# A change to a kernel

A Trainium2 kernel in Tile. Each change is traced through the code before it is run; then its result is given, and at the end why.

## The inputs

From the reference program:

~~~python
D_MODEL = 2048
BATCH = 1
SEQ = 512
DEPTH = 1
DEC_BATCH = 8
DEC_SEQ = 8
PAST_LEN = 4096
PAGE_SIZE = 128
N_META = 16
D_A = 1536
LRU_BLOCK = 128
N_LRU_BLOCKS = D_A // LRU_BLOCK
CONV_A = 4
LRU_C = 8.0
D_B = 1024
N_SC_GROUPS = 8
CONV_B = 3
D_MIX = D_A + D_B
D_IN = 2 * D_A + 3 * D_B
D_FF = 3 * D_MODEL
CONV_F = 3
EPS = 1e-6
kernel_name = "hymba_rglru_shortconv_convffn_step"
_first_inputs = setup_inputs
_narrow_inputs = setup_inputs
~~~

The reference program's inputs, by name, type and shape:

~~~text
x_prompt: float32 [1, 512, 2048]
x_sample: float32 [8, 8, 2048]
state_lru_h: float32 [1, 8, 1536]
state_lru_conv: float32 [1, 8, 3, 1536]
state_sconv: float32 [1, 8, 2, 1024]
state_ffn_conv: float32 [1, 8, 2, 6144]
meta_tokens: float32 [16, 2048]
g_mix: float32 [1, 2048]
w_in: float32 [1, 2048, 6144]
conv_a_w: float32 [1, 4, 1536]
conv_a_b: float32 [1, 1536]
w_gate_a: float32 [1, 12, 128, 128]
b_gate_a: float32 [1, 1536]
w_gate_x: float32 [1, 12, 128, 128]
b_gate_x: float32 [1, 1536]
lru_lambda: float32 [1, 1536]
conv_b_w: float32 [1, 3, 1024]
g_out_a: float32 [1, 1536]
g_out_b: float32 [1, 1024]
w_o: float32 [1, 2560, 2048]
g_ffn: float32 [1, 2048]
w_up: float32 [1, 2048, 12288]
conv_f_w: float32 [1, 3, 6144]
conv_f_b: float32 [1, 6144]
w_down: float32 [1, 6144, 2048]
g_final: float32 [2048]
~~~

## The kernel

This version passes the check below.

~~~python
from contextlib import ExitStack
import concourse.bass as bass
import concourse.tile as tile
from concourse import mybir
from concourse._compat import with_exitstack
F32 = mybir.dt.float32
F32R = mybir.dt.float32r
AF = mybir.ActivationFunctionType
ALU = mybir.AluOpType
P = 128
EPS = 1e-6
NM, NP, DB, DS = 16, 512, 8, 8
T = NM + NP + DB * DS
TP = NM + NP
KD = 16
NA, NB, NF = 12, 8, 48
T0 = 12
T1 = 16
NTM = T - T0
NTF = T - T1
_CSTS = [("g_mix", KD), ("caw", NA * 4), ("cab", NA), ("bga", NA), ("bgx", NA), ("lam", NA),
         ("cbw", NB * 3), ("go", NA + NB), ("gf", KD), ("cfw", NF * 3), ("cfb", NF),
         ("gz", KD), ("sh", NA * 8), ("src", NA * 24), ("ssc", NB * 16)]
CO = {}
_o = 0
for _n, _w in _CSTS:
    CO[_n] = (_o, _w)
    _o += _w
NCST = _o
SO = {}
_o = 0
for _n, _w in [("h", NA * 9), ("rc", NA * 27), ("sc", NB * 18)]:
    SO[_n] = (_o, _w)
    _o += _w
NST = _o
SEQ = ["A", "B", "A", "B", "A"] * 4
OCH = [4, 4, 4, 4, 3, 1]
DCH = [4] * 11 + [1, 3]
FIRST = 3
HALVES = [(0, 288), (288, 576)]
GATE_K = (11, 13)
def program():
    prog = []
    blocks = []
    na = nb = 0
    for s in SEQ:
        if s == "A":
            blocks.append(("A", na))
            na += 1
        else:
            blocks.append(("B", nb))
            nb += 1
    def ft_steps(job, col, src):
        return [((src, k, col), job, k, k == KD - 1) for k in range(KD)]
    def mixer_jobs(b):
        kind, n = b
        if kind == "A":
            return [ft_steps(("xa", n), n, "w_in"), ft_steps(("ga", n), NA + n, "w_in")]
        return [ft_steps((nm, n), 2 * NA + o + n, "w_in")
                for nm, o in (("gc", NB), ("vb", 2 * NB), ("gb", 0))]
    def gate_steps(n):
        return [(("w_gate_a", n, 0), ("gr", n), 0, True), (("w_gate_x", n, 0), ("gi", n), 0, True)]
    def with_gates(steps, n):
        ga, gx = gate_steps(n)
        return steps[:GATE_K[0]] + [ga] + steps[GATE_K[0]:GATE_K[1]] + [gx] + steps[GATE_K[1]:]
    def interleave(jobs):
        out = []
        for q in range(4):
            for j in jobs:
                out += j[4 * q:4 * q + 4]
        return out
    bounds = []
    e = 0
    for c in OCH:
        bounds.append((e, e + c))
        e += c
    nxt = 0
    def ochunk(c):
        a, z = bounds[c]
        out = []
        for f in range(KD):
            for j in range(a, z):
                kind, n = blocks[j]
                row = n if kind == "A" else NA + n
                out.append((("w_o", row, f), ("o", c, f), j, j == z - 1, j == a))
        return out
    jobs = []
    for b in blocks:
        js = mixer_jobs(b)
        if b[0] == "A" and b[1] > 0:
            js[1] = with_gates(js[1], b[1])
        jobs.append(js)
    first = jobs[0] + jobs[1]
    head, rest = first[:FIRST], first[FIRST:]
    prog += interleave(head)
    rest[0] = gate_steps(0) + rest[0]
    for j in rest:
        prog += j
    for i in range(2, len(blocks)):
        for j in jobs[i]:
            prog += j
        while nxt < len(OCH) - 1 and bounds[nxt][1] <= i:
            prog += ochunk(nxt)
            nxt += 1
    while nxt < len(OCH):
        prog += ochunk(nxt)
        nxt += 1
    bounds_f = []
    e = 0
    for c in DCH:
        bounds_f.append((e, e + c))
        e += c
    def dchunk(c, half=None):
        a, z = bounds_f[c]
        out = []
        for f in range(KD):
            for j in range(a, z):
                out.append((("w_down", j, f), ("d", c, f, half), j, j == z - 1, j == a))
        return out
    nxt = 0
    fj = []
    for n in range(NF):
        fj.append(ft_steps(("fg", n), n, "w_up"))
        fj.append(ft_steps(("fv", n), NF + n, "w_up"))
    prog += interleave(fj[:FIRST])
    fj[FIRST - 1] = None
    for i in range(FIRST, 2 * NF):
        prog += fj[i]
        if i % 2:
            while nxt < len(DCH) - 1 and bounds_f[nxt][1] <= i // 2:
                prog += dchunk(nxt)
                nxt += 1
    while nxt < len(DCH) - 1:
        prog += dchunk(nxt)
        nxt += 1
    for h in range(len(HALVES)):
        prog += dchunk(nxt, h)
    return prog
PROG = program()
RAW = 8
SPL = 4
NU = -(-len(PROG) // RAW)
@with_exitstack
def step_kernel(ctx: ExitStack, tc: tile.TileContext, w: bass.AP, x: bass.AP, cst: bass.AP,
                sfc: bass.AP,
                out: bass.AP, st: bass.AP, fst: bass.AP):
    nc = tc.nc
    pool = lambda n, b, **k: ctx.enter_context(tc.tile_pool(name=n, bufs=b, **k))
    one = pool("one", 1)
    raw_p = pool("raw", 2)
    spl_p = pool("spl", 5)
    ks_p = pool("ks", 5)
    wk = pool("wk", 1)
    ps_p = pool("ps", 3, space=bass.MemoryType.PSUM)
    aux_p = pool("aux", 1, space=bass.MemoryType.PSUM)
    C = one.tile([P, NCST], F32, name="C")
    S = one.tile([P, NST], F32, name="S")
    def cs(n):
        o, wd = CO[n]
        return C[:, o:o + wd]
    def cv(n, i, per=1):
        o, _ = CO[n]
        return C[:, o + i * per:o + (i + 1) * per]
    def ss(n, i, per):
        o, _ = SO[n]
        return S[:, o + i * per:o + (i + 1) * per]
    x1 = [one.tile([P, T], F32, name=f"x1_{k}") for k in range(KD)]
    ones = one.tile([P, P], F32, name="ones")
    epst = one.tile([P, 1], F32, name="epst")
    rstd = one.tile([P, T], F32, name="rstd")
    rsq = one.tile([P, T], F32, name="rsq")
    sp4 = one.tile([P, NA], F32, name="sp4")
    xh, xl = [None] * KD, [None] * KD
    V, A, G = nc.vector, nc.scalar, nc.gpsimd
    def tt(o, a, b, op, e=None):
        (e or V).tensor_tensor(out=o, in0=a, in1=b, op=op)
    def stt(o, a, s, b, op0, op1):
        V.scalar_tensor_tensor(out=o, in0=a, scalar=s, in1=b, op0=op0, op1=op1)
    def ts(o, a, s1, s2, op0, op1=None):
        if op1 is None:
            V.tensor_scalar(out=o, in0=a, scalar1=s1, scalar2=None, op0=op0)
        else:
            V.tensor_scalar(out=o, in0=a, scalar1=s1, scalar2=s2, op0=op0, op1=op1)
    def act(o, a, f, **k):
        A.activation(out=o, in_=a, func=f, **k)
    M, AD, SU = ALU.mult, ALU.add, ALU.subtract
    def smp(t, o, per):
        return t[:, o:o + DB * per].rearrange("p (b s) -> p b s", b=DB)
    raws, spls = {}, {}
    state = {"raw": 0, "spl": 0}
    def load_raw():
        u = state["raw"]
        t = raw_p.tile([P, RAW, P], F32, tag="raw", name="raw")
        if u < 6:
            for h in range(2):
                nc.sync.dma_start(out=t[:, 4 * h:4 * h + 4], in_=w[u, :, 4 * h:4 * h + 4])
        else:
            nc.sync.dma_start(out=t, in_=w[u])
        raws[u] = t
        state["raw"] += 1
    def split_next():
        q = state["spl"]
        u, h = divmod(q, RAW // SPL)
        while state["raw"] <= u:
            load_raw()
        src = raws[u][:, SPL * h:SPL * h + SPL]
        if h == RAW // SPL - 1:
            del raws[u]
        hi = spl_p.tile([P, SPL, P], F32R, tag="wh", name="wh")
        lo = spl_p.tile([P, SPL, P], F32R, tag="wl", name="wl")
        act(hi, src, AF.Copy)
        tt(lo, src, hi.bitcast(F32), SU)
        spls[q] = (hi, lo)
        state["spl"] += 1
    NQ = -(-len(PROG) // SPL)
    def weight(i, ahead):
        q = i // SPL
        while state["spl"] <= min(q + ahead, NQ - 1):
            split_next()
        for o in [o for o in spls if o < q]:
            del spls[o]
        hi, lo = spls[q]
        return hi[:, i % SPL, :], lo[:, i % SPL, :]
    def load_x(k):
        nc.scalar.dma_start(out=x1[k], in_=x[:, k, :])
    def split_x(k, c0, g):
        n = T - c0
        xh[k] = one.tile([P, T], F32R, tag=f"xh{k}", name=f"xh{k}")
        xl[k] = one.tile([P, T], F32R, tag=f"xl{k}", name=f"xl{k}")
        s = cv(g, k)
        act(xh[k][:, 0:n], x1[k][:, c0:T], AF.Copy, scale=s)
        stt(xl[k][:, 0:n], x1[k][:, c0:T], s, xh[k][:, 0:n].bitcast(F32), M, SU)
    ssq = {}
    def square_x(k, c0):
        n = T - c0
        if k == 0:
            ssq["t"] = wk.tile([P, 624], F32, tag="w9", name="ssq", bufs=1)
            act(ssq["t"][:, 0:n], x1[k][:, c0:T], AF.Square)
        else:
            sq = wk.tile([P, T], F32, tag="sq", name="sq", bufs=2)
            act(sq[:, 0:n], x1[k][:, c0:T], AF.Square)
            tt(ssq["t"][:, 0:n], ssq["t"][:, 0:n], sq[:, 0:n], AD, G)
    def col_sums(src, n):
        a = aux_p.tile([P, 2, 512], F32, tag="aux", name="aux")
        m = n // 2
        for h in range(2):
            nc.tensor.matmul(a[:, h, 0:m], ones, src[:, h * m:(h + 1) * m], start=True, stop=True)
        return a[:, :, 0:m]
    def row_norm(n):
        a = col_sums(ssq["t"][:, 0:n], n)
        m = n // 2
        d = rsq[:, 0:n].rearrange("p (h m) -> p h m", h=2)
        ts(d, a, 1.0 / (KD * P), EPS, M, AD)
        V.reciprocal(out=rsq[:, 0:n], in_=rsq[:, 0:n])
        act(rstd[:, 0:n], rsq[:, 0:n], AF.Sqrt)
    def decay():
        sm = lambda n: one.tile([P, NA], F32, tag=n, name=n)
        y, e, s, s2, p = sm("dy"), sm("de"), sm("dsx"), sm("ds2"), sm("dp")
        lam = cs("lam")
        ts(y, lam, -1.0, None, M)
        tt(y, lam, y, ALU.max)
        act(e, y, AF.Tanh, scale=1.0 / 32)
        ts(s, e, 1.0, None, AD)
        V.reciprocal(out=s, in_=s)
        ts(e, e, -1.0, 1.0, M, AD)
        tt(e, e, s, M)
        for _ in range(4):
            tt(e, e, e, M)
        ts(s, e, 2.0, None, AD)
        V.reciprocal(out=s, in_=s)
        tt(s, s, e, M)
        tt(s2, s, s, M)
        ts(p, s2, 1.0 / 15, 1.0 / 13, M, AD)
        for j in (11, 9, 7, 5, 3, 1):
            tt(p, p, s2, M)
            ts(p, p, 1.0 / j, None, AD)
        tt(p, p, s, M)
        ts(y, lam, -1.0, 0.0, M, ALU.max)
        ts(y, y, 4.0, None, M)
        stt(sp4, p, 8.0, y, M, AD)
    live = {}
    ks = {}
    def prompt_even(ps, n):
        return ps[:, :, 0:n // 2]
    def group_norm(y, j, g):
        sq = wk.tile([P, T], F32, tag="sq", name="sq", bufs=2)
        act(sq[:, 0:NTM], y[:, 0:NTM], AF.Square)
        a = col_sums(sq[:, 0:NTM], NTM)
        act(sq[:, 0:NTM].rearrange("p (h m) -> p h m", h=2), a, AF.Sqrt, scale=1.0 / P, bias=epst)
        V.reciprocal(out=sq[:, 0:NTM], in_=sq[:, 0:NTM])
        stt(y[:, 0:NTM], y[:, 0:NTM], cv("go", g), sq[:, 0:NTM], M, M)
        hi = ks_p.tile([P, NTM], F32R, tag="kh", name="kh")
        lo = ks_p.tile([P, NTM], F32R, tag="kl", name="kl")
        act(hi, y[:, 0:NTM], AF.Copy)
        tt(lo, y[:, 0:NTM], hi.bitcast(F32), SU)
        ks[j] = (hi, lo)
    XW = 3 + TP + DB * 11
    CW = TP + DB * 11
    def done_xa(n, ps):
        xg = wk.tile([P, 624], F32, tag="w0", name="xg", bufs=1)
        G.memset(xg[:, 0:3], 0.0)
        G.tensor_copy(out=smp(xg, 531, 11)[:, :, 0:3],
                      in_=cv("src", n, 24).rearrange("p (b s) -> p b s", b=DB))
        tt(xg[:, 3:531].rearrange("p (h m) -> p h m", h=2), ps[:, :, 0:264],
           rstd[:, 0:TP].rearrange("p (h m) -> p h m", h=2), M)
        tt(smp(xg, 531, 11)[:, :, 3:11], ps[:, 1, 264:328].rearrange("p (b s) -> p b s", b=DB),
           smp(rstd, TP, 8), M)
        xc = wk.tile([P, 624], F32, tag="w1", name="xc", bufs=1)
        o = xc[:, 0:CW]
        ts(o, xg[:, 0:CW], cv("caw", 4 * n), cv("cab", n), M, AD)
        for k in range(1, 4):
            stt(o, xg[:, k:k + CW], cv("caw", 4 * n + k), o, M, AD)
        s = ss("rc", n, 27)
        G.tensor_copy(out=s[:, 0:3], in_=xg[:, 528:531])
        G.tensor_copy(out=s[:, 3:27].rearrange("p (b s) -> p b s", b=DB),
                      in_=smp(xg, 531, 11)[:, :, 8:11])
        ch = wk.tile([P, 624], F32R, tag="w2", name="ch", bufs=1)
        cl = wk.tile([P, 624], F32R, tag="w3", name="cl", bufs=1)
        act(ch[:, 0:CW], o, AF.Copy)
        tt(cl[:, 0:CW], o, ch[:, 0:CW].bitcast(F32), SU)
        live["xc", n] = (xc, ch, cl)
    def done_gr(n, ps):
        r = wk.tile([P, 624], F32, tag="w4", name="r", bufs=1)
        act(r[:, 0:CW].rearrange("p (h m) -> p h m", h=2), ps[:, :, 0:CW // 2], AF.Sigmoid,
            bias=cv("bga", n))
        act(r[:, 0:CW], r[:, 0:CW], AF.Tanh, scale=sp4[:, n:n + 1])
        live["t", n] = r
    def done_gi(n, ps):
        xc, _, _ = live.pop(("xc", n))
        t = live.pop(("t", n))[:, 0:CW]
        i = wk.tile([P, 624], F32, tag="w5", name="i", bufs=1)[:, 0:CW]
        act(i.rearrange("p (h m) -> p h m", h=2), ps[:, :, 0:CW // 2], AF.Sigmoid,
            bias=cv("bgx", n))
        q = wk.tile([P, 624], F32, tag="w6", name="q", bufs=1)[:, 0:CW]
        act(q, t, AF.Sqrt, scale=4.0)
        tt(i, i, xc[:, 0:CW], M)
        ts(t, t, 1.0, None, AD)
        V.reciprocal(out=t, in_=t)
        tt(q, q, t, M)
        tt(i, i, q, M)
        ts(t, t, 2.0, -1.0, M, AD)
        G.memset(smp(t, TP, 11)[:, :, 0:3], 0.0)
        G.memset(smp(i, TP, 11)[:, :, 0:2], 0.0)
        G.tensor_copy(out=smp(i, TP, 11)[:, :, 2:3],
                      in_=cv("sh", n, 8).rearrange("p (b s) -> p b s", b=DB))
        h = q
        V.tensor_tensor_scan(out=h, data0=t, data1=i, initial=0.0, op0=M, op1=AD)
        s = ss("h", n, 9)
        G.tensor_copy(out=s[:, 0:1], in_=h[:, TP - 1:TP])
        G.tensor_copy(out=s[:, 1:9].rearrange("p (b s) -> p b s", b=DB),
                      in_=smp(h, TP, 11)[:, :, 10:11])
        live["h", n] = h
        finish_a(n)
    def done_ga(n, ps):
        g = wk.tile([P, 624], F32, tag="w7", name="g", bufs=2)
        tt(g[:, 0:NTM].rearrange("p (h m) -> p h m", h=2), ps[:, :, 0:NTM // 2],
           rstd[:, T0:T].rearrange("p (h m) -> p h m", h=2), M)
        act(g[:, 0:NTM], g[:, 0:NTM], AF.Gelu_apprx_tanh)
        live["g", n] = g
        finish_a(n)
    def finish_a(n):
        if ("h", n) not in live or ("g", n) not in live:
            return
        h, g = live.pop(("h", n)), live.pop(("g", n))
        m = TP - T0
        tt(g[:, 0:m], g[:, 0:m], h[:, T0:TP], M)
        tt(smp(g, m, 8), smp(g, m, 8), smp(h, TP, 11)[:, :, 3:11], M)
        group_norm(g, SEQI["A", n], n)
    MP = TP - T0
    def done_gc(n, ps):
        c = wk.tile([P, 624], F32, tag="w8", name="c", bufs=1)
        tt(c[:, 0:MP].rearrange("p (h m) -> p h m", h=2), ps[:, :, 0:MP // 2],
           rsq[:, T0:TP].rearrange("p (h m) -> p h m", h=2), M)
        tt(c[:, MP:NTM], ps[:, 1, MP // 2:MP // 2 + 64], rsq[:, TP:T], M)
        live["c", n] = c
    def done_vb(n, ps):
        c = live.pop(("c", n))
        u = wk.tile([P, 624], F32, tag="w9", name="u", bufs=1)
        G.memset(u[:, 0:2], 0.0)
        G.tensor_copy(out=smp(u, 2 + MP, 10)[:, :, 0:2],
                      in_=cv("ssc", n, 16).rearrange("p (b s) -> p b s", b=DB))
        tt(u[:, 2:2 + MP].rearrange("p (h m) -> p h m", h=2), ps[:, :, 0:MP // 2],
           c[:, 0:MP].rearrange("p (h m) -> p h m", h=2), M)
        tt(smp(u, 2 + MP, 10)[:, :, 2:10],
           ps[:, 1, MP // 2:MP // 2 + 64].rearrange("p (b s) -> p b s", b=DB), smp(c, MP, 8), M)
        o = c[:, 0:MP + 80]
        ts(o, u[:, 0:MP + 80], cv("cbw", 3 * n), None, M)
        for k in (1, 2):
            stt(o, u[:, k:k + MP + 80], cv("cbw", 3 * n + k), o, M, AD)
        s = ss("sc", n, 18)
        G.tensor_copy(out=s[:, 0:2], in_=u[:, MP:MP + 2])
        G.tensor_copy(out=s[:, 2:18].rearrange("p (b s) -> p b s", b=DB),
                      in_=smp(u, 2 + MP, 10)[:, :, 8:10])
        live["uc", n] = c
    def done_gb(n, ps):
        c = live.pop(("uc", n))
        y = wk.tile([P, 624], F32, tag="w7", name="y", bufs=2)
        tt(y[:, 0:NTM].rearrange("p (h m) -> p h m", h=2), ps[:, :, 0:NTM // 2],
           rstd[:, T0:T].rearrange("p (h m) -> p h m", h=2), M)
        tt(y[:, 0:MP], y[:, 0:MP], c[:, 0:MP], M)
        tt(smp(y, MP, 8), smp(y, MP, 8), smp(c, MP, 10)[:, :, 2:10], M)
        group_norm(y, SEQI["B", n], NA + n)
    def done_o(c, f, ps):
        v = x1[f][:, T0:T].rearrange("p (h m) -> p h m", h=2)
        tt(v, ps[:, :, 0:NTM // 2], v, AD)
        if c == len(OCH) - 1:
            split_x(f, T0, "gf")
            square_x(f, T0)
            if f == KD - 1:
                row_norm(NTM)
    def done_fg(n, ps):
        b = wk.tile([P, 624], F32, tag="w0" if n % 2 else "w1", name="fb", bufs=1)
        G.tensor_copy(out=smp(b, MP, 10)[:, :, 0:2],
                      in_=live["sfc"][:, 16 * n:16 * n + 16].rearrange("p (b s) -> p b s", b=DB))
        tt(b[:, 0:MP].rearrange("p (h m) -> p h m", h=2), ps[:, :, 0:MP // 2],
           rstd[:, 0:MP].rearrange("p (h m) -> p h m", h=2), M)
        tt(smp(b, MP, 10)[:, :, 2:10],
           ps[:, 1, MP // 2:MP // 2 + 64].rearrange("p (b s) -> p b s", b=DB), smp(rstd, MP, 8), M)
        o = wk.tile([P, 624], F32, tag="w4" if n % 2 else "w5", name="fo", bufs=1)[:, 0:592]
        ts(o, b[:, 2:594], cv("cfw", 3 * n), None, M)
        for k in (1, 2):
            stt(o, b[:, 2 + k:594 + k], cv("cfw", 3 * n + k), o, M, AD)
        s = live["fst"][:, 18 * n:18 * n + 18]
        G.tensor_copy(out=s[:, 0:2], in_=b[:, MP - 2:MP])
        G.tensor_copy(out=s[:, 2:18].rearrange("p (b s) -> p b s", b=DB),
                      in_=smp(b, MP, 10)[:, :, 8:10])
        act(o, o, AF.Gelu_apprx_tanh, bias=cv("cfb", n))
        live["fo", n] = o
    def done_fv(n, ps):
        o = live.pop(("fo", n))
        v = wk.tile([P, 624], F32, tag="w6" if n % 2 else "w8", name="fv", bufs=1)
        tt(v[:, 0:NTF].rearrange("p (h m) -> p h m", h=2), ps[:, :, 0:NTF // 2],
           rstd[:, 4:4 + NTF].rearrange("p (h m) -> p h m", h=2), M)
        tt(v[:, 0:NP], v[:, 0:NP], o[:, 0:NP], M)
        tt(smp(v, NP, 8), smp(v, NP, 8), smp(o, NP, 10)[:, :, 2:10], M)
        hi = ks_p.tile([P, NTM], F32R, tag="kh", name="kh")
        lo = ks_p.tile([P, NTM], F32R, tag="kl", name="kl")
        act(hi[:, 0:NTF], v[:, 0:NTF], AF.Copy)
        tt(lo[:, 0:NTF], v[:, 0:NTF], hi[:, 0:NTF].bitcast(F32), SU)
        ks[100 + n] = (hi, lo)
    def done_d(c, f, half, ps):
        if half is None:
            v = x1[f][:, T1:T].rearrange("p (h m) -> p h m", h=2)
            tt(v, ps[:, :, 0:NTF // 2], v, AD)
            return
        a, z = HALVES[half]
        n = z - a
        v = x1[f][:, T1 + a:T1 + z]
        tt(v, ps[:, 0, 0:n], v, AD)
        if f == 0:
            live["sz"] = wk.tile([P, 624], F32, tag="w9", name="sz", bufs=1)
            act(live["sz"][:, 0:n], v, AF.Square)
        else:
            sq = wk.tile([P, T], F32, tag="sq", name="sq", bufs=2)
            act(sq[:, 0:n], v, AF.Square)
            tt(live["sz"][:, 0:n], live["sz"][:, 0:n], sq[:, 0:n], AD, G)
        if f < KD - 1:
            return
        sz = live["sz"]
        au = aux_p.tile([P, 2, 512], F32, tag="aux", name="aux")
        nc.tensor.matmul(au[:, 0, 0:n], ones, sz[:, 0:n], start=True, stop=True)
        rz = wk.tile([P, 624], F32, tag="w7", name="rz", bufs=2)
        act(rz[:, 0:n], au[:, 0, 0:n], AF.Sqrt, scale=1.0 / (KD * P), bias=epst)
        V.reciprocal(out=rz[:, 0:n], in_=rz[:, 0:n])
        for k in range(KD):
            vk = x1[k][:, T1 + a:T1 + z]
            stt(vk, vk, cv("gz", k), rz[:, 0:n], M, M)
            nc.sync.dma_start(out=out[:, k, a:z], in_=vk)
    SEQI = {}
    cnt = {"A": 0, "B": 0}
    for j, s_ in enumerate(SEQ):
        SEQI[s_, cnt[s_]] = j
        cnt[s_] += 1
    def spans(job):
        nm = job[0]
        if nm == "xa":
            return [(0, 264), (264, 328)]
        if nm in ("ga", "gb"):
            return [(T0, 290), (T0 + 290, 290)]
        if nm in ("gc", "vb"):
            return [(T0, 258), (T0 + 258, 322)]
        if nm in ("gr", "gi"):
            return [(0, 308), (308, 308)]
        if nm == "o":
            return [(0, 290), (290, 290)]
        if nm == "fg":
            return [(0, 258), (258, 322)]
        if nm == "fv":
            return [(4, 288), (292, 288)]
        if job[3] is None:
            return [(0, 288), (288, 288)]
        a, z = HALVES[job[3]]
        return [(a, z - a)]
    done = {"xa": done_xa, "ga": done_ga, "gc": done_gc, "vb": done_vb, "gb": done_gb,
            "gr": done_gr, "gi": done_gi, "o": done_o, "fg": done_fg, "fv": done_fv, "d": done_d}
    o_, w_ = CO["g_mix"]
    nc.scalar.dma_start(out=C[:, o_:o_ + w_], in_=cst[:, o_:o_ + w_])
    V.memset(ones, 1.0)
    V.memset(epst, EPS)
    for k in range(4):
        load_x(k)
    nx = [4]
    psum = {}
    for i, step in enumerate(PROG):
        wt, job, k, last = step[:4]
        first = step[4] if len(step) > 4 else (k == 0 or job[0] in ("gr", "gi"))
        wh, wl = weight(i, 5 if i >= 48 else min(5, 2 + i // 8))
        if i < 64 and job == ("xa", 0):
            if k % 4 == 0:
                for kk in range(nx[0], min(nx[0] + 4, KD)):
                    load_x(kk)
                nx[0] = min(nx[0] + 4, KD)
                if k == 12:
                    nc.scalar.dma_start(out=C[:, o_ + w_:], in_=cst[:, o_ + w_:])
            split_x(k, 0, "g_mix")
            square_x(k, 0)
            if k == KD - 1:
                row_norm(T)
                decay()
        nm = job[0]
        if nm in ("gr", "gi"):
            _, rh, rl = live["xc", job[1]]
        elif nm == "o":
            rh, rl = ks[k]
        elif nm == "d":
            rh, rl = ks[100 + k]
        else:
            rh, rl = xh[k], xl[k]
        if job not in psum:
            if nm in ("gr", "gi"):
                psum[job] = aux_p.tile([P, 2, 512], F32, tag="aux", name="aux")
            else:
                psum[job] = ps_p.tile([P, 2, 512], F32, tag="ps", name="ps")
        ps = psum[job]
        sp = spans(job)
        for m, (l, r) in enumerate(((wh, rh), (wh, rl), (wl, rh))):
            for b, (c0, n) in enumerate(sp):
                nc.tensor.matmul(ps[:, b, 0:n], l, r[:, c0:c0 + n],
                                 start=(first and m == 0), stop=(last and m == 2))
        if last:
            del psum[job]
            done[nm](*job[1:], ps)
        if i + 1 < len(PROG) and nm == "o" and PROG[i + 1][1][0] == "fg":
            nc.gpsimd.dma_start(out=st, in_=S)
            live["sfc"] = wk.tile([P, NF * 16], F32, tag="w2", name="sfc", bufs=1)
            live["fst"] = wk.tile([P, NF * 18], F32, tag="w3", name="fst", bufs=1)
            nc.gpsimd.dma_start(out=live["sfc"], in_=sfc)
        if job == ("fv", NF - 1) and last:
            nc.gpsimd.dma_start(out=fst, in_=live["fst"])
def _tiles(a):
    r, c = a.shape
    return a.reshape(r // P, P, c // P, P)
def _fm(a, per):
    import numpy as np
    a = np.asarray(a).reshape(per, -1, P)
    return a.transpose(2, 1, 0).reshape(P, -1)
def kernel(**inputs):
    import numpy as np
    import concourse.bacc as _bacc
    from concourse.bass_utils import run_bass_kernel_spmd as _run
    I = {k: np.asarray(v) for k, v in inputs.items()}
    src = {n: _tiles(I[n][0]) for n in ("w_in", "w_o", "w_up", "w_down")}
    gates = {n: I[n][0] for n in ("w_gate_a", "w_gate_x")}
    W = np.zeros((NU, P, RAW, P), np.float32)
    for i, step in enumerate(PROG):
        n, a, b = step[0]
        u, o = divmod(i, RAW)
        W[u, :, o, :] = gates[n][a] if n in gates else src[n][a, :, b, :]
    tok = np.concatenate([I["meta_tokens"], I["x_prompt"][0],
                          I["x_sample"].reshape(DB * DS, -1)], axis=0)
    X = np.ascontiguousarray(tok.reshape(T, KD, P).transpose(2, 1, 0))
    parts = {
        "g_mix": _fm(I["g_mix"][0], 1), "caw": _fm(I["conv_a_w"][0], 4),
        "cab": _fm(I["conv_a_b"][0], 1), "bga": _fm(I["b_gate_a"][0], 1),
        "bgx": _fm(I["b_gate_x"][0], 1), "lam": _fm(I["lru_lambda"][0], 1),
        "cbw": _fm(I["conv_b_w"][0], 3),
        "go": np.concatenate([_fm(I["g_out_a"][0], 1), _fm(I["g_out_b"][0], 1)], axis=1),
        "gf": _fm(I["g_ffn"][0], 1), "cfw": _fm(I["conv_f_w"][0], 3),
        "cfb": _fm(I["conv_f_b"][0], 1), "gz": _fm(I["g_final"], 1),
        "sh": _fm(I["state_lru_h"][0], 8), "src": _fm(I["state_lru_conv"][0], 24),
        "ssc": _fm(I["state_sconv"][0], 16),
    }
    cst = np.ascontiguousarray(np.concatenate([parts[n] for n, _ in _CSTS], axis=1))
    arrays = {"w": W, "x": X, "cst": cst,
              "sfc": np.ascontiguousarray(_fm(I["state_ffn_conv"][0], 16))}
    nc = _bacc.Bacc("TRN2", target_bir_lowering=False, num_devices=1)
    args = [nc.dram_tensor(n, a.shape, mybir.dt.from_np(a.dtype), kind="ExternalInput").ap()
            for n, a in arrays.items()]
    args.append(nc.dram_tensor("y", (P, KD, NTF), F32, kind="ExternalOutput").ap())
    args.append(nc.dram_tensor("st", (P, NST), F32, kind="ExternalOutput").ap())
    args.append(nc.dram_tensor("fst", (P, NF * 18), F32, kind="ExternalOutput").ap())
    with tile.TileContext(nc) as tc:
        step_kernel(tc, *args)
    r = _run(nc, [arrays], core_ids=[0])
    y = np.asarray(r.results[0]["y"]).transpose(2, 1, 0).reshape(NTF, KD * P)
    s = np.asarray(r.results[0]["st"])
    def state(a, tiles, per):
        a = a.reshape(P, tiles, 9, per).transpose(2, 3, 1, 0).reshape(9, per, tiles * P)
        return a[None, 0:1], a[None, 1:9]
    so = {n: s[:, o:o + wd] for n, (o, wd) in SO.items()}
    ph, sh = state(so["h"], NA, 1)
    prc, src_ = state(so["rc"], NA, 3)
    psc, ssc = state(so["sc"], NB, 2)
    pfc, sfc = state(np.asarray(r.results[0]["fst"]), NF, 2)
    c = np.ascontiguousarray
    return (c(y[None, 0:NP]), c(y[NP:].reshape(DB, DS, -1)), c(ph[:, :, 0]), c(prc), c(psc), c(pfc),
            c(sh[:, :, 0]), c(src_), c(ssc), c(sfc))
~~~

## The check

Each version is built for the chip and then run in the instruction-level simulator with its race detector on. The run must end, and the outputs must be finite and agree with the reference within bounds. A version can fail by a data race, a semaphore race, a deadlock, NaN or inf, wrong values, a read of memory that it has not written, or a refusal by the build. The simulator fills memory that was never written with NaN and refuses most reads of bytes that still belong to an earlier tile. Tile gives a tile its slot at its first write; tiles of one tag take their slots in the order in which the code first writes them, while other ready work may be reordered; a deadlock over slots is found when the kernel is built. The race detector takes semaphore waits and drains, with what follows from them, as order. Queue order serves between TensorE's matmuls and transposes, except in the row-tile case below; on another engine it does not order a compute instruction's write after an earlier compute instruction's read, whatever the distance. It also counts as data races, when nothing orders them, two engines on one PSUM bank and 32-partition quadrant, reads included; two matmuls from different row tiles of one tiling mode into one bank and quadrant; and two Pool instructions in which different Q7 cores both read or both write the same 16 partitions, the cores being counted from each operand's start partition. A wait on an engine's compute instruction covers its earlier compute instructions. Most reads of SBUF or PSUM bytes last written under another tensor's name are refused, padding included.

## Change 1, to the kernel above

~~~diff
--- before.py
+++ after.py
@@ -15,6 +15,7 @@
 KD = 16
 NA, NB, NF = 12, 8, 48
 T0 = 12
+AHEAD = 4
 T1 = 16
 NTM = T - T0
 NTF = T - T1
@@ -33,12 +34,12 @@
     SO[_n] = (_o, _w)
     _o += _w
 NST = _o
-SEQ = ["A", "B", "A", "B", "A"] * 4
-OCH = [4, 4, 4, 4, 3, 1]
-DCH = [4] * 11 + [1, 3]
+WAIT_A, WAIT_B = 24, 12
+SEQ = ["A", "A", "B", "A", "B"] * 4
+OCH = [4, 4, 4, 3, 2, 3]
+DCH = [4] * 10 + [3, 2, 3]
 FIRST = 3
-HALVES = [(0, 288), (288, 576)]
-GATE_K = (11, 13)
+PARTS = [(0, 320), (320, 576)]
 def program():
     prog = []
     blocks = []
@@ -60,14 +61,11 @@
                 for nm, o in (("gc", NB), ("vb", 2 * NB), ("gb", 0))]
     def gate_steps(n):
         return [(("w_gate_a", n, 0), ("gr", n), 0, True), (("w_gate_x", n, 0), ("gi", n), 0, True)]
-    def with_gates(steps, n):
-        ga, gx = gate_steps(n)
-        return steps[:GATE_K[0]] + [ga] + steps[GATE_K[0]:GATE_K[1]] + [gx] + steps[GATE_K[1]:]
     def interleave(jobs):
         out = []
-        for q in range(4):
+        for k in range(KD):
             for j in jobs:
-                out += j[4 * q:4 * q + 4]
+                out.append(j[k])
         return out
     bounds = []
     e = 0
@@ -84,26 +82,36 @@
                 row = n if kind == "A" else NA + n
                 out.append((("w_o", row, f), ("o", c, f), j, j == z - 1, j == a))
         return out
-    jobs = []
+    todo = []
     for b in blocks:
         js = mixer_jobs(b)
-        if b[0] == "A" and b[1] > 0:
-            js[1] = with_gates(js[1], b[1])
-        jobs.append(js)
-    first = jobs[0] + jobs[1]
-    head, rest = first[:FIRST], first[FIRST:]
-    prog += interleave(head)
-    rest[0] = gate_steps(0) + rest[0]
-    for j in rest:
-        prog += j
-    for i in range(2, len(blocks)):
-        for j in jobs[i]:
-            prog += j
-        while nxt < len(OCH) - 1 and bounds[nxt][1] <= i:
-            prog += ochunk(nxt)
-            nxt += 1
+        for j in js:
+            todo.append(("ft", j))
+        if b[0] == "A":
+            todo.append(("g", gate_steps(b[1])))
+        todo.append(("end", None))
+    head = [t for t in todo if t[0] == "ft"][:FIRST]
+    prog += interleave([t[1] for t in head])
+    owed = []
+    def put(steps):
+        for n, t in enumerate(steps):
+            prog.append(t)
+            if owed and n % 2 == 1:
+                prog.append(owed.pop(0))
+    i = 0
+    for kind, t in todo:
+        if kind == "ft":
+            if not any(t is h[1] for h in head):
+                put(t)
+        elif kind == "g":
+            owed += t
+        else:
+            while nxt < len(OCH) - 2 and bounds[nxt][1] <= i:
+                put(ochunk(nxt))
+                nxt += 1
+            i += 1
     while nxt < len(OCH):
-        prog += ochunk(nxt)
+        put(ochunk(nxt))
         nxt += 1
     bounds_f = []
     e = 0
@@ -127,19 +135,27 @@
     for i in range(FIRST, 2 * NF):
         prog += fj[i]
         if i % 2:
-            while nxt < len(DCH) - 1 and bounds_f[nxt][1] <= i // 2:
+            while nxt < len(DCH) - 2 and bounds_f[nxt][1] <= i // 2:
                 prog += dchunk(nxt)
                 nxt += 1
     while nxt < len(DCH) - 1:
         prog += dchunk(nxt)
         nxt += 1
-    for h in range(len(HALVES)):
+    for h in range(len(PARTS)):
         prog += dchunk(nxt, h)
     return prog
 PROG = program()
-RAW = 8
 SPL = 4
-NU = -(-len(PROG) // RAW)
+RAW = 2 * SPL
+NLAST = KD * DCH[-1]
+NBODY = len(PROG) - NLAST * len(PARTS)
+def groups():
+    g = [list(range(i, min(i + SPL, NBODY))) for i in range(0, NBODY, SPL)]
+    e = NBODY + NLAST
+    return g + [list(range(i, min(i + SPL, e))) for i in range(NBODY, e, SPL)]
+GROUPS = groups()
+NGB = -(-NBODY // SPL)
+NU = -(-len(GROUPS) // 2)
 @with_exitstack
 def step_kernel(ctx: ExitStack, tc: tile.TileContext, w: bass.AP, x: bass.AP, cst: bass.AP,
                 sfc: bass.AP,
@@ -166,6 +182,7 @@
         return S[:, o + i * per:o + (i + 1) * per]
     x1 = [one.tile([P, T], F32, name=f"x1_{k}") for k in range(KD)]
     ones = one.tile([P, P], F32, name="ones")
+    ones_r = one.tile([P, P], F32R, name="ones_r")
     epst = one.tile([P, 1], F32, name="epst")
     rstd = one.tile([P, T], F32, name="rstd")
     rsq = one.tile([P, T], F32, name="rsq")
@@ -191,38 +208,49 @@
     def load_raw():
         u = state["raw"]
         t = raw_p.tile([P, RAW, P], F32, tag="raw", name="raw")
-        if u < 6:
+        if u < 4:
             for h in range(2):
-                nc.sync.dma_start(out=t[:, 4 * h:4 * h + 4], in_=w[u, :, 4 * h:4 * h + 4])
+                nc.sync.dma_start(out=t[:, SPL * h:SPL * h + SPL], in_=w[u, :, SPL * h:SPL * h + SPL])
         else:
             nc.sync.dma_start(out=t, in_=w[u])
         raws[u] = t
         state["raw"] += 1
     def split_next():
         q = state["spl"]
-        u, h = divmod(q, RAW // SPL)
+        u, h = divmod(q, 2)
         while state["raw"] <= u:
             load_raw()
-        src = raws[u][:, SPL * h:SPL * h + SPL]
-        if h == RAW // SPL - 1:
+        n = len(GROUPS[q])
+        src = raws[u][:, SPL * h:SPL * h + n]
+        if h or q == len(GROUPS) - 1:
             del raws[u]
-        hi = spl_p.tile([P, SPL, P], F32R, tag="wh", name="wh")
-        lo = spl_p.tile([P, SPL, P], F32R, tag="wl", name="wl")
-        act(hi, src, AF.Copy)
-        tt(lo, src, hi.bitcast(F32), SU)
+        if q < NGB:
+            hi = spl_p.tile([P, SPL, P], F32R, tag="wh", name="wh")
+            lo = spl_p.tile([P, SPL, P], F32R, tag="wl", name="wl")
+        else:
+            hi = one.tile([P, SPL, P], F32R, tag=f"xh{q - NGB}", name="lh")
+            lo = one.tile([P, SPL, P], F32R, tag=f"xl{q - NGB}", name="ll")
+        if q == 0:
+            V.tensor_copy(out=hi[:, 0:n], in_=src)
+        else:
+            act(hi[:, 0:n], src, AF.Copy)
+        tt(lo[:, 0:n], src, hi[:, 0:n].bitcast(F32), SU)
         spls[q] = (hi, lo)
         state["spl"] += 1
-    NQ = -(-len(PROG) // SPL)
     def weight(i, ahead):
-        q = i // SPL
-        while state["spl"] <= min(q + ahead, NQ - 1):
+        if i >= NBODY:
+            q, o = divmod((i - NBODY) % NLAST, SPL)
+            q += NGB
+        else:
+            q, o = divmod(i, SPL)
+        while state["spl"] <= min(q + ahead, len(GROUPS) - 1):
             split_next()
-        for o in [o for o in spls if o < q]:
-            del spls[o]
+        for p in [p for p in spls if p < min(q, NGB)]:
+            del spls[p]
         hi, lo = spls[q]
-        return hi[:, i % SPL, :], lo[:, i % SPL, :]
+        return hi[:, o, :], lo[:, o, :]
     def load_x(k):
-        nc.scalar.dma_start(out=x1[k], in_=x[:, k, :])
+        nc.sync.dma_start(out=x1[k], in_=x[:, k, :])
     def split_x(k, c0, g):
         n = T - c0
         xh[k] = one.tile([P, T], F32R, tag=f"xh{k}", name=f"xh{k}")
@@ -282,18 +310,34 @@
     ks = {}
     def prompt_even(ps, n):
         return ps[:, :, 0:n // 2]
-    def group_norm(y, j, g):
-        sq = wk.tile([P, T], F32, tag="sq", name="sq", bufs=2)
-        act(sq[:, 0:NTM], y[:, 0:NTM], AF.Square)
-        a = col_sums(sq[:, 0:NTM], NTM)
-        act(sq[:, 0:NTM].rearrange("p (h m) -> p h m", h=2), a, AF.Sqrt, scale=1.0 / P, bias=epst)
-        V.reciprocal(out=sq[:, 0:NTM], in_=sq[:, 0:NTM])
-        stt(y[:, 0:NTM], y[:, 0:NTM], cv("go", g), sq[:, 0:NTM], M, M)
-        hi = ks_p.tile([P, NTM], F32R, tag="kh", name="kh")
-        lo = ks_p.tile([P, NTM], F32R, tag="kl", name="kl")
-        act(hi, y[:, 0:NTM], AF.Copy)
-        tt(lo, y[:, 0:NTM], hi.bitcast(F32), SU)
-        ks[j] = (hi, lo)
+    later = []
+    def defer(n, fn):
+        later.append([n, fn])
+    def group_norm(y, j, g, wait):
+        y = y[:, 0:NTM]
+        m = NTM // 2
+        sq = wk.tile([P, T], F32, tag="sq", name="sq", bufs=2)[:, 0:NTM]
+        sh = wk.tile([P, 624], F32R, tag="w4", name="sh", bufs=1)[:, 0:NTM]
+        sl = wk.tile([P, 624], F32R, tag="w5", name="sl", bufs=1)[:, 0:NTM]
+        act(sq, y, AF.Square)
+        act(sh, sq, AF.Copy)
+        tt(sl, sq, sh.bitcast(F32), SU)
+        def rest():
+            a = aux_p.tile([P, 2, 512], F32, tag="aux", name="aux")
+            for r in (sh, sl):
+                for h in range(2):
+                    nc.tensor.matmul(a[:, h, 0:m], ones_r, r[:, h * m:(h + 1) * m],
+                                     start=r is sh, stop=r is sl)
+            act(sq.rearrange("p (h m) -> p h m", h=2), a[:, :, 0:m], AF.Sqrt, scale=1.0 / P,
+                bias=epst)
+            V.reciprocal(out=sq, in_=sq)
+            stt(y, y, cv("go", g), sq, M, M)
+            hi = ks_p.tile([P, NTM], F32R, tag="kh", name="kh")
+            lo = ks_p.tile([P, NTM], F32R, tag="kl", name="kl")
+            act(hi, y, AF.Copy)
+            tt(lo, y, hi.bitcast(F32), SU)
+            ks[j] = (hi, lo)
+        defer(wait, rest)
     XW = 3 + TP + DB * 11
     CW = TP + DB * 11
     def done_xa(n, ps):
@@ -365,7 +409,7 @@
         m = TP - T0
         tt(g[:, 0:m], g[:, 0:m], h[:, T0:TP], M)
         tt(smp(g, m, 8), smp(g, m, 8), smp(h, TP, 11)[:, :, 3:11], M)
-        group_norm(g, SEQI["A", n], n)
+        group_norm(g, SEQI["A", n], n, WAIT_A)
     MP = TP - T0
     def done_gc(n, ps):
         c = wk.tile([P, 624], F32, tag="w8", name="c", bufs=1)
@@ -399,15 +443,16 @@
            rstd[:, T0:T].rearrange("p (h m) -> p h m", h=2), M)
         tt(y[:, 0:MP], y[:, 0:MP], c[:, 0:MP], M)
         tt(smp(y, MP, 8), smp(y, MP, 8), smp(c, MP, 10)[:, :, 2:10], M)
-        group_norm(y, SEQI["B", n], NA + n)
+        group_norm(y, SEQI["B", n], NA + n, WAIT_B)
     def done_o(c, f, ps):
         v = x1[f][:, T0:T].rearrange("p (h m) -> p h m", h=2)
         tt(v, ps[:, :, 0:NTM // 2], v, AD)
         if c == len(OCH) - 1:
-            split_x(f, T0, "gf")
-            square_x(f, T0)
+            for k in ([f - 1] if f else []) + ([f] if f == KD - 1 else []):
+                split_x(k, T0, "gf")
+                square_x(k, T0)
             if f == KD - 1:
-                row_norm(NTM)
+                defer(9, lambda: row_norm(NTM))
     def done_fg(n, ps):
         b = wk.tile([P, 624], F32, tag="w0" if n % 2 else "w1", name="fb", bufs=1)
         G.tensor_copy(out=smp(b, MP, 10)[:, :, 0:2],
@@ -443,10 +488,11 @@
             v = x1[f][:, T1:T].rearrange("p (h m) -> p h m", h=2)
             tt(v, ps[:, :, 0:NTF // 2], v, AD)
             return
-        a, z = HALVES[half]
+        a, z = PARTS[half]
         n = z - a
         v = x1[f][:, T1 + a:T1 + z]
         tt(v, ps[:, 0, 0:n], v, AD)
+        end = half == len(PARTS) - 1
         if f == 0:
             live["sz"] = wk.tile([P, 624], F32, tag="w9", name="sz", bufs=1)
             act(live["sz"][:, 0:n], v, AF.Square)
@@ -454,18 +500,41 @@
             sq = wk.tile([P, T], F32, tag="sq", name="sq", bufs=2)
             act(sq[:, 0:n], v, AF.Square)
             tt(live["sz"][:, 0:n], live["sz"][:, 0:n], sq[:, 0:n], AD, G)
-        if f < KD - 1:
-            return
-        sz = live["sz"]
+        if f in ONPOOL:
+            act(v, v, AF.Copy, scale=cv("gz", f))
+        if f == KD - 1:
+            sz = live["sz"]
+            if end:
+                final_norm(sz, a, n, end)
+            else:
+                defer(4, lambda: final_norm(sz, a, n, end))
+    ONPOOL = (2, 5, 8, 11, 14)
+    def final_norm(sz, a, n, end):
         au = aux_p.tile([P, 2, 512], F32, tag="aux", name="aux")
         nc.tensor.matmul(au[:, 0, 0:n], ones, sz[:, 0:n], start=True, stop=True)
-        rz = wk.tile([P, 624], F32, tag="w7", name="rz", bufs=2)
-        act(rz[:, 0:n], au[:, 0, 0:n], AF.Sqrt, scale=1.0 / (KD * P), bias=epst)
-        V.reciprocal(out=rz[:, 0:n], in_=rz[:, 0:n])
-        for k in range(KD):
-            vk = x1[k][:, T1 + a:T1 + z]
-            stt(vk, vk, cv("gz", k), rz[:, 0:n], M, M)
-            nc.sync.dma_start(out=out[:, k, a:z], in_=vk)
+        rz = wk.tile([P, 624], F32, tag="w7", name="rz", bufs=2)[:, 0:n]
+        act(rz, au[:, 0, 0:n], AF.Sqrt, scale=1.0 / (KD * P), bias=epst)
+        V.reciprocal(out=rz, in_=rz)
+        for g in range(KD // 2):
+            def two(g=g):
+                if end:
+                    t = one.tile([P, 2, T // 2], F32, tag=("xh%d" if g % 2 else "xl%d") % (12 + g // 2),
+                                 name="yo")
+                for k in (2 * g, 2 * g + 1):
+                    vk = x1[k][:, T1 + a:T1 + a + n]
+                    o = t[:, k % 2, 0:n] if end else vk
+                    if k in ONPOOL:
+                        tt(o, vk, rz, M, G)
+                    else:
+                        stt(o, vk, cv("gz", k), rz, M, M)
+                    if not end:
+                        nc.sync.dma_start(out=out[:, k, a:a + n], in_=vk)
+                if end:
+                    nc.sync.dma_start(out=out[:, 2 * g:2 * g + 2, a:a + n], in_=t[:, :, 0:n])
+            if end:
+                two()
+            else:
+                defer(2 + 3 * g, two)
     SEQI = {}
     cnt = {"A": 0, "B": 0}
     for j, s_ in enumerate(SEQ):
@@ -489,34 +558,41 @@
             return [(4, 288), (292, 288)]
         if job[3] is None:
             return [(0, 288), (288, 288)]
-        a, z = HALVES[job[3]]
+        a, z = PARTS[job[3]]
         return [(a, z - a)]
     done = {"xa": done_xa, "ga": done_ga, "gc": done_gc, "vb": done_vb, "gb": done_gb,
             "gr": done_gr, "gi": done_gi, "o": done_o, "fg": done_fg, "fv": done_fv, "d": done_d}
+    V.memset(epst, EPS)
+    act(epst, epst, AF.Copy)
     o_, w_ = CO["g_mix"]
     nc.scalar.dma_start(out=C[:, o_:o_ + w_], in_=cst[:, o_:o_ + w_])
+    load_x(0)
+    load_raw()
+    for k in range(1, 4):
+        load_x(k)
     V.memset(ones, 1.0)
-    V.memset(epst, EPS)
-    for k in range(4):
-        load_x(k)
-    nx = [4]
+    act(ones_r, ones, AF.Copy)
     psum = {}
+    nload, nsplit = 4, 0
+    mm = None
     for i, step in enumerate(PROG):
         wt, job, k, last = step[:4]
         first = step[4] if len(step) > 4 else (k == 0 or job[0] in ("gr", "gi"))
-        wh, wl = weight(i, 5 if i >= 48 else min(5, 2 + i // 8))
-        if i < 64 and job == ("xa", 0):
-            if k % 4 == 0:
-                for kk in range(nx[0], min(nx[0] + 4, KD)):
-                    load_x(kk)
-                nx[0] = min(nx[0] + 4, KD)
-                if k == 12:
+        if i < FIRST * KD and i % FIRST == 0:
+            while nload < min(k + 5, KD):
+                load_x(nload)
+                nload += 1
+                if nload == KD:
                     nc.scalar.dma_start(out=C[:, o_ + w_:], in_=cst[:, o_ + w_:])
-            split_x(k, 0, "g_mix")
-            square_x(k, 0)
-            if k == KD - 1:
-                row_norm(T)
+            while nsplit < min(k + 3, KD):
+                split_x(nsplit, 0, "g_mix")
+                square_x(nsplit, 0)
+                nsplit += 1
+            if k == 14:
+                with tc.issue_after(mm.ins):
+                    row_norm(T)
                 decay()
+        wh, wl = weight(i, min(AHEAD, i // 4) if i < NBODY - 32 else AHEAD + (i - NBODY + 32) // 4)
         nm = job[0]
         if nm in ("gr", "gi"):
             _, rh, rl = live["xc", job[1]]
@@ -535,11 +611,19 @@
         sp = spans(job)
         for m, (l, r) in enumerate(((wh, rh), (wh, rl), (wl, rh))):
             for b, (c0, n) in enumerate(sp):
-                nc.tensor.matmul(ps[:, b, 0:n], l, r[:, c0:c0 + n],
-                                 start=(first and m == 0), stop=(last and m == 2))
+                mm = nc.tensor.matmul(ps[:, b, 0:n], l, r[:, c0:c0 + n],
+                                      start=(first and m == 0), stop=(last and m == 2))
         if last:
             del psum[job]
             done[nm](*job[1:], ps)
+        due = [e for e in later if e[0] <= 0]
+        later[:] = [e for e in later if e[0] > 0]
+        for e in later:
+            e[0] -= 1
+        if due:
+            with tc.issue_after(mm.ins):
+                for e in due:
+                    e[1]()
         if i + 1 < len(PROG) and nm == "o" and PROG[i + 1][1][0] == "fg":
             nc.gpsimd.dma_start(out=st, in_=S)
             live["sfc"] = wk.tile([P, NF * 16], F32, tag="w2", name="sfc", bufs=1)
@@ -562,9 +646,9 @@
     src = {n: _tiles(I[n][0]) for n in ("w_in", "w_o", "w_up", "w_down")}
     gates = {n: I[n][0] for n in ("w_gate_a", "w_gate_x")}
     W = np.zeros((NU, P, RAW, P), np.float32)
-    for i, step in enumerate(PROG):
-        n, a, b = step[0]
-        u, o = divmod(i, RAW)
+    for q, i, o in [(q, i, j) for q, g in enumerate(GROUPS) for j, i in enumerate(g)]:
+        u, o = q // 2, q % 2 * SPL + o
+        n, a, b = PROG[i][0]
         W[u, :, o, :] = gates[n][a] if n in gates else src[n][a, :, b, :]
     tok = np.concatenate([I["meta_tokens"], I["x_prompt"][0],
                           I["x_sample"].reshape(DB * DS, -1)], axis=0)
~~~

### Trace

1. The hunks in order.
- Constants: `AHEAD`, `WAIT_A, WAIT_B = 24, 12`, a new `SEQ` starting "A","A","B", new `OCH` and `DCH`, and `PARTS` for `HALVES`.
- `program()`: the head is interleaved step by step. Gate steps go into `owed`, and `put` inserts one after every odd `n` of the next job. Two chunks are held to the end.
- `GROUPS`, `NGB`, `NU`: weight packing. The last chunk's weights use tags `xh{..}`/`xl{..}`.
- `ones_r`: a new F32R tile.
- `load_raw`, `split_next`, `weight`, `load_x`: new indices, and x loads move to the sync queue.
- `group_norm`: takes F32R tiles from tags `w4` and `w5`. Its tail, with an `aux` PSUM tile, is deferred.
- `done_o`, `done_d`, `final_norm`: deferred norms, Pool multiplies, and `yo` tiles in old `xh`/`xl` tags.
- Main loop: load and split order, the `later` list, `issue_after`.
- Host packing follows `GROUPS`.

2. Sums first. `OCH` is 4+4+4+3+2+3 = 20, the length of `SEQ`, which holds 12 A and 8 B. `DCH` is 40+3+2+3 = 48 = `NF`. `NLAST` = 16·3 = 48, which is 12 groups of four, so tags `xh0`..`xh11`; `yo` uses numbers 12..15. `PARTS` pieces are 320 and 256 columns, each within one 512-column bank. These counts agree.

3. Weight indices. For i ≥ `NBODY`, `divmod((i - NBODY) % NLAST, SPL)` serves both halves from the same 12 groups. Host slot `u = q // 2`, `o = q % 2 * SPL + o` matches `divmod(q, 2)` and `src = raws[u][:, SPL * h:SPL * h + n]`. A short last body group is written only `0:n`, and only those entries are used. Closed.

4. New writers. `epst` gets a memset before `act(epst, epst, AF.Copy)`. `ones_r` is written from `ones` before any tail reads it. `row_norm(T)` runs at k = 14, where `min(k + 3, KD)` = 16, so all 16 squares are already in `ssq`. `mm` holds a matmul by then.

5. Run the new program's start. `head` is xa0, ga0, xa1, interleaved: steps 0..47, with xa0, ga0, xa1 finishing at 45, 46, 47. The "g" entry of block 0 sets `owed` to gr0, gi0. xa1 is skipped as a head job. `put(ga1)` gives n=0 at 48, n=1 at 49, gr0 at 50, n=2 and n=3 at 51 and 52, gi0 at 53, and n=4..15 at 54..65. The "g" of block 1 then owes gr1, gi1. `put(gc0)` gives 66, 67, gr1 at 68, 69, 70, gi1 at 71.

6. First question: does xa1 at 47 strand the single `w1`, `w2`, `w3` slots? xa1's `xc` waits for block 0's `xc`, `ch`, `cl`, whose last readers are the gate matmuls at 50 and 53 and `tt(i, i, xc[:, 0:CW], M)`. Those need `aux`, `w4`, `w5`, `w6`, and nothing of xa1's. `xg` has its own tag `w0`, so xa1's PSUM can be drained. ga1 takes the `ps` slot that xa0 freed. Ready work may pass the blocked vector instructions, so no cycle forms here.

7. Next the deferred norm. At step 53 `done_gi(0)` calls `finish_a(0)`; `live["g", 0]` has existed since step 46, so `group_norm(g, ..., WAIT_A)` runs. It takes `sh` from tag `w4` (bufs=1) and `sl` from `w5` (bufs=1), writes both at once, and defers `rest` with 24. The same pass of the loop decrements it to 23. It reaches 0 after step 76, and `due` catches it at step 77.

8. Tag `w4` by first write is then: r0 (step 50), sh0 (53), r1 (gr1, 68). r0 ends with block 0's scan, which precedes sh0, so sh0 gets the slot. r1 can take the slot only when sh0 is released, after its last reader. That reader is in `rest`: `nc.tensor.matmul(a[:, h, 0:m], ones_r, r[:, h * m:(h + 1) * m], ...)` at step 77, nine steps after gr1.

9. Could that matmul be scheduled ahead of r1? It writes `a = aux_p.tile(..., tag="aux")`, from a pool of one buffer. From step 50 on, `aux` by first write is: gr0, gi0, gr1 (68), gi1 (71), a (77). That activation is itself the first write of r1 in `w4`.

10. The ring is complete: r1's activation waits for sh0's release; sh0's release waits for the matmul into `a`; `a` waits for gi1's and so gr1's `aux` slot; gr1's slot waits for r1's activation. Reordering other ready work does not help, because first writes within each tag follow the code. `issue_after(mm.ins)` only adds order on the tensor queue and frees nothing. Tag `w5` has the same shape with sl0 and gi1's `i`.

11. Is this confined to adjacent A blocks, and does any line break it? The removed `group_norm` did its column sums immediately, so its `aux` use came before the next gate. Here no line makes `rest` due before `gr1`: 53+24 = 77 against 68. For an A followed by a B the next gate comes much later, but the first pair of A blocks is enough.

12. Remaining places, briefly. The `ks` keys exist when chunks need them: chunk 0 is put at block 4's end, well past block 3's tail, and chunk 5 follows 32 steps of chunk 4, longer than `WAIT_B`. The Pool multiplies read `x1` and `rz` in SBUF only, which is legal since the Trainium skill says GpSimd cannot access PSUM. No tracing error shows in the printed lines.

13. Weighing: the slot cycle over `w4` and `aux` between steps 53 and 77 holds on every schedule, and the build would meet it before any simulated value or race. The forecast is a deadlock found when the kernel is built.

Verdict before the run: it deadlocks (chance of passing: 3 in 100).

### Result

The version deadlocked.

~~~text
DeadlockException: Deadlock detected!
Tile xg_2613 (needed by I-2614, InstMemset from kernel.py::345) is waiting for a slot of tag 'w0' of pool 'wk' (bufs=1); all of that tag's slots are held by xg_1421.
Tile aux_892 (needed by I-893, InstMatmult from kernel.py::614) is waiting for a slot of tag 'aux' (without tag= or offset=, a tile's tag is its name) of pool 'aux' (bufs=1); all of that tag's slots are held by aux_870.
Tile r_877 (needed by I-878, InstActivation from kernel.py::202) is waiting for a slot of tag 'w4' of pool 'wk' (bufs=1); all of that tag's slots are held by sh_757.
Tile u_3351 (needed by I-3352, InstMemset from kernel.py::423) is waiting for a slot of tag 'w9' of pool 'wk' (bufs=1); all of that tag's slots are held by u_1851.
Tile y_1282 (needed by I-1283, InstTensorTensor from kernel.py::193) is waiting for a slot of tag 'w7' of pool 'wk' (bufs=2); all of that tag's slots are held by g_661, g_850.
Tile xc_1426 (needed by I-1427, InstTensorScalarPtr from kernel.py::200) is waiting for a slot of tag 'w1' of pool 'wk' (bufs=1); all of that tag's slots are held by xc_675.
Tile raw_1735 (needed by I-1736, InstDMACopy from kernel.py::215) is waiting for a slot of tag 'raw' (without tag= or offset=, a tile's tag is its name) of pool 'raw' (bufs=2); all of that tag's slots are held by raw_1590, raw_1673.
Tile wh_1645 (needed by I-1647, InstActivation from kernel.py::202) is waiting for a slot of tag 'wh' (without tag= or offset=, a tile's tag is its name) of pool 'spl' (bufs=5); all of that tag's slots are held by wh_1437, wh_1468, wh_1557, wh_1592, wh_721.
Tile ps_1722 (needed by I-1723, InstMatmult from kernel.py::614) is waiting for a slot of tag 'ps' (without tag= or offset=, a tile's tag is its name) of pool 'ps' (bufs=3); all of that tag's slots are held by ps_1169, ps_1441, ps_1561.
[cut]
~~~

## Why change 1 failed

Another version passed the same check. Against the failing version:

~~~diff
--- before.py
+++ after.py
@@ -35,8 +35,8 @@
     _o += _w
 NST = _o
 WAIT_A, WAIT_B = 24, 12
-SEQ = ["A", "A", "B", "A", "B"] * 4
-OCH = [4, 4, 4, 3, 2, 3]
+SEQ = ["A", "B", "A", "A", "B"] * 4
+OCH = [4, 3, 4, 4, 2, 3]
 DCH = [4] * 10 + [3, 2, 3]
 FIRST = 3
 PARTS = [(0, 320), (320, 576)]
~~~

The cycle is over two single-buffer tags. `FIRST = 3` puts xa0, ga0 and xa1 into the head, so only 14 steps, twelve of ga1 and two of gc0, lie between block 0's last gate and block 1's first: gr0 50, gi0 53, gr1 68, gi1 71. At 53 `group_norm` writes `sh` and `sl` into `w4` and `w5`, then defers the column sums by `WAIT_A` = 24, so `rest` is due at step 77. gr1's sigmoid must first-write its `r` in `w4` before the matmul that would release `sh` is written. That matmul needs `aux`, behind gi1's tile, which waits for gr1's tile to be drained by that same sigmoid.

The message prints both edges: `r_877` waits on `sh_757`, and `aux_892`, wanted by matmul I-893, waits on `aux_870`. The ids carry no job, but `r` is written only in `done_gr`, line 614 is also the line that writes `ps_1722`, so it is the main loop's matmul, which writes `aux` only for gates, and the order `sh_757`, `g_850`, `aux_870`, `r_877`, `aux_892` is that of steps 53, 65, 68, 68 and 71: gr1 and gi1. Most other lines are work queued behind.

One buffer per tag is in the code and the message; first writes in code order is the rule stated under the check.

The repair's `SEQ` starts "A","B". The head then takes gc0 instead of xa1. Its first adjacent pair, blocks 2 and 3, has gi1 at 119, the tail due at 143 and gr2 at 150, so the slot is free in time. That cures this order, though the ring stays possible in the code whenever gates come sooner than the tail.

On a chip. The build stops while the instructions are being ordered, so no program exists and nothing reaches a chip.

The trace in hindsight. The forecast was right, by the real cause. Steps 7 to 10 decided it: 53, 68, 71 and 77 recount correctly, and the message shows both the `w4` and the `aux` edge.

Step 3 is false in "A short last body group is written only `0:n`": `NBODY` is 792 + 320 + 1536 + 720 = 3368, exactly 842 groups of four, so no short group exists.

Step 11 asks "Is this confined to adjacent A blocks" and leaves the boundary open. The repair keeps "A","A" and passes, so adjacency alone is not the fault; the skipped xa1 in the head is what shortens the gap from 31 steps to 15. The message bears step 6 out: the holder of `w1`, `xc_675`, is numbered between `g_661` and `sh_757`, so it is xa1's `xc`, which did get its slot.

To carry over. When a change defers a tile's last reader by a step count, count the steps to the next first write of every single-buffer tag it holds or needs, including program positions where a job was already moved into a prologue.
